# A change to a kernel

A Trainium2 kernel in raw Bass. Each change is traced through the code before it is run; then its result is given, and at the end why.

## The inputs

From the reference program:

~~~python
D_MODEL = 1024
BATCH = 1
SEQ = 512
DEPTH = 1
D_MIX = D_MODEL
RMS_EPS = 1e-6
MLSTM_HEADS = 4
MLSTM_DQK = 128
MLSTM_DV = 128
MLSTM_CHUNK = 64
MLA_HEADS = 4
MLA_Q_RANK = 256
MLA_KV_RANK = 128
MLA_NOPE = 128
MLA_ROPE = 64
MLA_DV = 128
MLA_DQK = MLA_NOPE + MLA_ROPE
ATTN_Q_BLOCK = 128
ROPE_THETA = 10000.0
PEER_HEADS = 8
PEER_N_KEYS = 128
PEER_N_EXPERTS = PEER_N_KEYS * PEER_N_KEYS
PEER_D_KEY = 256
PEER_TOPK = 16
PEER_TOKEN_BLOCK = 128
IN_SPLITS = (
    MLSTM_HEADS * MLSTM_DQK,
    MLSTM_HEADS * MLSTM_DQK,
    MLSTM_HEADS * MLSTM_DV,
    MLSTM_HEADS * MLSTM_DV,
    MLSTM_HEADS,
    MLSTM_HEADS,
    MLA_Q_RANK,
    MLA_KV_RANK,
    MLA_ROPE,
)
D_IN = sum(IN_SPLITS)
kernel_name = 'hybrid_mlstm_mla_peer_layer'
_drawn_inputs = setup_inputs
def setup_inputs(seed: int = 0) -> dict:
    key = jax.random.key(seed)
    ks = jax.random.split(key, 24)
    f32 = jnp.float32
    def normal(k, shape, scale):
        return jax.random.normal(k, shape, f32) * scale
    def gain(k, shape):
        return 1.0 + 0.02 * jax.random.normal(k, shape, f32)
    x = jax.random.normal(ks[0], (BATCH, SEQ, D_MODEL), f32)
    offsets = jax.random.randint(ks[1], (BATCH, 1), 0, 1024, dtype=jnp.int32)
    positions = (offsets + jnp.arange(SEQ, dtype=jnp.int32)[None, :]).astype(jnp.int32)
    return {
        'x': x,
        'positions': positions,
        'attn_norm_g': gain(ks[2], (DEPTH, D_MODEL)),
        'w_in': normal(ks[3], (DEPTH, D_MODEL, D_IN), D_MODEL ** -0.5),
        'b_igate': normal(ks[4], (DEPTH, MLSTM_HEADS), 0.1),
        'b_fgate': jnp.linspace(3.0, 6.0, MLSTM_HEADS, dtype=f32)[None, :] + normal(ks[5], (DEPTH, MLSTM_HEADS), 0.1),
        'mlstm_norm_g': gain(ks[6], (DEPTH, MLSTM_HEADS * MLSTM_DV)),
        'cq_norm_g': gain(ks[7], (DEPTH, MLA_Q_RANK)),
        'w_uq': normal(ks[8], (DEPTH, MLA_Q_RANK, MLA_HEADS * MLA_DQK), MLA_Q_RANK ** -0.5),
        'ckv_norm_g': gain(ks[9], (DEPTH, MLA_KV_RANK)),
        'w_ukv': normal(ks[10], (DEPTH, MLA_KV_RANK, MLA_HEADS * (MLA_NOPE + MLA_DV)), MLA_KV_RANK ** -0.5),
        'q_norm_g': gain(ks[11], (DEPTH, MLA_DQK)),
        'k_norm_g': gain(ks[12], (DEPTH, MLA_DQK)),
        'w_out': normal(ks[13], (DEPTH, D_MIX, D_MODEL), D_MIX ** -0.5),
        'ffn_norm_g': gain(ks[14], (DEPTH, D_MODEL)),
        'peer_w_q': normal(ks[15], (DEPTH, D_MODEL, PEER_HEADS * PEER_D_KEY), D_MODEL ** -0.5),
        'peer_keys_1': normal(ks[16], (DEPTH, PEER_N_KEYS, PEER_D_KEY // 2), (PEER_D_KEY // 2) ** -0.5),
        'peer_keys_2': normal(ks[17], (DEPTH, PEER_N_KEYS, PEER_D_KEY // 2), (PEER_D_KEY // 2) ** -0.5),
        'peer_u': normal(ks[18], (DEPTH, PEER_N_EXPERTS, D_MODEL), D_MODEL ** -0.5),
        'peer_v': normal(ks[19], (DEPTH, PEER_N_EXPERTS, D_MODEL), PEER_HEADS ** -0.5),
    }
def setup_inputs(seed=0):
    import zlib
    import numpy as np
    out = dict(_drawn_inputs(seed))
    spreads = {}
    factors = {'b_igate': 64.0,
     'mlstm_norm_g': 26.317,
     'cq_norm_g': 6.922,
     'ckv_norm_g': 5.536,
     'q_norm_g': 6.882,
     'k_norm_g': 6.886,
     'ffn_norm_g': 8.0}
    for name, (base, spread) in spreads.items():
        noise = np.random.default_rng([zlib.crc32(name.encode()), seed]).standard_normal(out[name].shape)
        drawn = base * np.exp(spread * noise) if base else spread * noise
        out[name] = jnp.asarray(drawn.astype(out[name].dtype))
    for name, factor in factors.items():
        out[name] = (out[name] * factor).astype(out[name].dtype)
    return out
~~~

## The kernel

This version passes the check below. Parts that the changes do not touch are left out, as marked.

~~~python
import itertools
from contextlib import ExitStack
import concourse.bass as bass
import numpy as np
from concourse import mybir
F32 = mybir.dt.float32
F32R = mybir.dt.float32r
I32 = mybir.dt.int32
U32 = mybir.dt.uint32
ALU = mybir.AluOpType
ACT = mybir.ActivationFunctionType
AX_X = mybir.AxisListType.X
P = 128
D = 1024
S = 512
TB = S // P
KD = D // P
H = 4
DH = 128
ROPE = 64
HALF = ROPE // 2
DQK = DH + ROPE
QR, KVR = 256, 128
D_IN = 4 * H * DH + 2 * H + QR + KVR + ROPE
COL_G = 4 * H * DH
NW = D_IN - COL_G
N_Q = 2 * H
N_KV = N_Q + QR
N_KR = N_KV + KVR
UNIT = 2 * DH
UNITS = COL_G // UNIT
EPS = 1e-6
PH = 8
NK = 128
TOPK = 16
NEG = -1e30
LOWEST = -3.0e38
TWO_PI = 2.0 * np.pi
MAGIC = 1.5 * 2.0**23
RUNS = []
# ... lines 41 to 49 left out
CAND = _pos
C_ID, C_IOTA, C_MIN, C_NEG, C_FREQ, C_GQ, C_GK = 0, 128, 256, 384, 512, 544, 736
C_OFF = 928
C_W = 960
PACK = float(2**15)
V_ATT, V_ML, V_CQ, V_CKV, V_BI, V_BF = 0, 8, 12, 14, 15, 16
V_W = 17
E_BLOCKS = NK
GROUP = 4
PAIR = 2 * GROUP
V_RING = 8
GROUPS = E_BLOCKS // GROUP
KEPT = 3
SAVED = E_BLOCKS - KEPT * GROUP
ND = S - P
NE = 32
NA = ND - NE
T1 = P + NE
SLOTS = PH * TOPK
CHUNK = 32
CHUNKS = NA // CHUNK
BATCH = 4
BATCHES = NA // BATCH
PRE_BODY, PRE_TRIPS = 4, 18
MAIN_BODY, MAIN_TRIPS = 8, 6
OH_RING = 4
RING = 4
MAIN_BATCHES = 16
PER_BLOCK = 3 * KD
PER_BATCH = MAIN_BODY * PER_BLOCK // MAIN_BATCHES
BATCHES_IN = [(2 * j, 2 * j + 1) for j in range(MAIN_BODY)]
PRE = PRE_BODY * PRE_TRIPS
POST = PRE + MAIN_BODY * MAIN_TRIPS
POOL_FIRST, SHARE_FROM = 16, 20
Z_BANKS = 2
POST_ADDS = 1
LEAD = 3
assert E_BLOCKS - POST == 2 * RING and PRE_BODY == RING and MAIN_BODY % RING == 0
assert MAIN_BATCHES * MAIN_TRIPS >= BATCHES > MAIN_BATCHES * (MAIN_TRIPS - 1) and MAIN_BATCHES * BATCH == 2 * CHUNK
EXP_TRIP, TRI_TRIP = PRE_TRIPS - 3, PRE_TRIPS - 2
NORM_AT, TAB_AT = 62, 68
SHARED = list(range(SHARE_FROM, POST, 2))
DOTS = [""] * POST + ["aa"] * 4 + [""] * 4
# ... lines 93 to 99 left out
U_DOTS = SLOTS + NE
GATHERS = 2 * U_DOTS
for _n in range(POST + 4, E_BLOCKS):
    DOTS[_n] = "w" * POST_ADDS
ALL_DOTS = "".join(DOTS)
# ... lines 105 to 107 left out
ORDER = [(kind, ALL_DOTS[:x].count(kind)) for x, kind in enumerate(ALL_DOTS)]
def dots_before(n):
    return len("".join(DOTS[:n]))
DOTS_PRE = dots_before(PRE)
GELU_TRIP = 4
ADDS_LEFT = GATHERS - dots_before(E_BLOCKS)
ADD_GROUPS = GROUPS - 2
def adds_of(g):
    return g * ADDS_LEFT // ADD_GROUPS - (g - 1) * ADDS_LEFT // ADD_GROUPS if g <= ADD_GROUPS else 0
assert "b" not in "".join(DOTS[PRE + GELU_TRIP * MAIN_BODY:])
PIECE_SIZE = 1800
CHOOSE_SIZES = (400, 2400, 1000, 3100, 1000, 1900, 600, 3350, 3350, 3350, 3350, 200, 400, 700)
Y_BANKS = (4, 5, 6, 7, 2, 3, 0, 1)
LAG_T, LAG_V = 2, 4
def attention_units():
    return [(h, t) for h in range(H) for t in (0, 1, 2, 3)]
# ... lines 124 to 162 left out
JOBS = front_jobs()
INDEX = {name: n for n, (name, _) in enumerate(JOBS)}
ENGINE_OF = dict(JOBS)
NTH = {name: sum(e == eng for _, e in JOBS[: n + 1]) for n, (name, eng) in enumerate(JOBS)}
D_OFF = [0, 512, 896, 1152]
D_ALL = 1280
MID = 11
WO_AT = 5
LAST_OF_UNIT = [(n, h) for n in ("mq", "mk") for h in (1, 3)] + [(n, i, TB - 1) for n in ("mv", "mo") for i in (0, 1)]
def build(nc, a):
    ctx = ExitStack()
    with ctx:
        base = 16512
        def at(name, kb, shape, dt=F32):
            return nc.alloc_sbuf_tensor_at(name, shape, dt, offset=base + int(kb * 1024))
        def sem(name):
            return ctx.enter_context(nc.semaphore(name))
        fence = ctx.enter_context(nc.sbuf_tensor("whole_sbuf", [P, (212800 // 4)], F32))
        ps = ctx.enter_context(nc.psum_tensor("banks", [P, 8, 512], F32))
# ... lines 182 to 197 left out
        wi_hi = at("wi_hi", 89.5, [P, 2, KD, UNIT], F32R)
        wi_lo = at("wi_lo", 105.5, [P, 2, KD, UNIT], F32R)
# ... lines 200 to 227 left out
        qkT = at("qkT", 65.5, [P, 4, H, S])
# ... lines 229 to 288 left out
        ROW_KB = {kb: at(f"rows_{kb}", kb, [P, D]) for kb in (110, 114, 195, 199, 38, 42, 46, 50, 162, 118, 122, 126, 130, 34, 177)}
        WIDE, MAIN, POST_KB, LATE = (110, 114, 195, 199, 38, 42, 46, 50), (110, 114, 195, 199), (162, 110, 114), (118, 122, 126, 130, 34, 177)
        U_WIDE = DOTS_PRE // len(WIDE) * len(WIDE)
        POST_TURNS = 3
        U_LATE = U_DOTS + POST_TURNS * len(POST_KB)
        U_SLOT = [WIDE[s % len(WIDE)] if s < U_WIDE else MAIN[s % len(MAIN)] if s < U_DOTS
                  else POST_KB[(s - U_DOTS) % len(POST_KB)] if s < U_LATE
                  else (LATE + POST_KB)[(s - U_LATE) % (len(POST_KB) + len(LATE))] for s in range(len(ORDER))]
        U_ROWS = len(WIDE)
        U_NTH = [U_SLOT[:s].count(U_SLOT[s]) for s in range(len(ORDER))]
        U_BEFORE = [max([x for x in range(s) if U_SLOT[x] == U_SLOT[s]], default=None) for s in range(len(ORDER))]
        V_KB = (38, 42, 46, 50, 62, 66, 54, 58)
# ... lines 301 to 308 left out
        w_hi = [at(f"w_hi{q}", kb, [P, GROUP, NA], F32R) for q, kb in enumerate((186, 166))]
        w_lo = [at(f"w_lo{q}", kb, [P, GROUP, NA], F32R) for q, kb in enumerate((191.5, 171.5))]
        yT = at("yT", 86, [P, KD, ND])
        h2_first = ps[:, 2:4, :].rearrange("p b d -> p (b d)")
        act_d = nc.dram_tensor("act_scratch", [E_BLOCKS, P, NA], F32).ap()
        h2x_d = nc.dram_tensor("h2x_scratch", [NE, D], F32).ap()
        gate_d = nc.dram_tensor("gate_scratch", [NK // PAIR, P, CHUNKS, PAIR, CHUNK], F32).ap()
# ... lines 316 to 321 left out
        wihi_ready = sem("wihi_ready")
        wilo_ready = sem("wilo_ready")
        hhi_ready = sem("hhi_ready")
        keys_in = sem("keys_in")
        pos_in = sem("pos_in")
# ... lines 327 to 344 left out
        xT_in = [sem(f"xT_in{k}") for k in range(KD)]
        hlo_ready = sem("hlo_ready")
        rr_ready = sem("rr_ready")
        mqk_scaled = sem("mqk_scaled")
        fabs_ready = sem("fabs_ready")
        ln_ready = sem("ln_ready")
        m_ready = sem("m_ready")
        em_ready = sem("em_ready")
        c_sq = sem("c_sq")
        c_ready = sem("c_ready")
        kr_ready = sem("kr_ready")
        qk_sq = sem("qk_sq")
        ang_ready = sem("ang_ready")
        trig_ready = sem("trig_ready")
        ones_ready = sem("ones_ready")
        dpre_ready = sem("dpre_ready")
        dexp_ready = sem("dexp_ready")
        den_ready = sem("den_ready")
        h_scaled = sem("h_scaled")
        h_sq_ready = sem("h_sq_ready")
        h_root = sem("h_root")
        h_normed = sem("h_normed")
        qk_ready = sem("qk_ready")
        rowmax_ready = sem("rowmax_ready")
        mixed_ready = sem("mixed_ready")
        x2_ready = sem("x2_ready")
        x2_sq = sem("x2_sq")
        h2_ready = sem("h2_ready")
        h2hi_ready = sem("h2hi_ready")
        h2lo_ready = sem("h2lo_ready")
        gate_pre = sem("gate_pre")
        gate_exp = sem("gate_exp")
        tri_ready = sem("tri_ready")
        triT_done = sem("triT_done")
        u_in = [sem(f"u_in{i}") for i in range(4)]
        uhi_ready = sem("uhi_ready")
        ulo_pool = sem("ulo_pool")
        ulo_dve = sem("ulo_dve")
        z_done = sem("z_done")
        act_ready = sem("act_ready")
        act_saved = [sem(f"act_saved{i}") for i in range(RING)]
        oh_ready = sem("oh_ready")
        oh_square = sem("oh_square")
        oh_scalar = sem("oh_scalar")
        tab_ready = sem("tab_ready")
# ... lines 390 to 419 left out
        def bank(job):
            return ps[:, INDEX[job] % 8, :]
        def arrived(eng, job):
            eng.wait_ge(bank_done, INDEX[job] + 1)
        def emptied(eng, job):
            eng.wait_ge(freed[ENGINE_OF[job]], NTH[job])
        def free(ins, job):
            ins.then_inc(freed[ENGINE_OF[job]], 1)
        def gate_bank(b):
            return ps[:, 4 + b % 4, :].rearrange("p (w n) -> p w n", w=BATCH)
        def lo_slot(n):
            return n % 4 if n < POST else n % 2
# ... lines 432 to 446 left out
        def staged_at(b):
            chunk, t0 = divmod(b * BATCH, CHUNK)
            return stage[chunk][:, :, t0:t0 + BATCH]
        block = ctx.enter_context(nc.Block())
        @block.sync
        def _(sp):
            w_v = a["w_in"].rearrange("(k p) n -> p k n", p=P)
            def load_unit(r):
                if r >= 3:
                    sp.wait_ge(wilo_ready, r - 2)
                sp.dma_start(wi_raw[:, r % 3, :, :], w_v[:, :, r * UNIT:(r + 1) * UNIT]).then_inc(wi_in[r % 3], 16)
            load_unit(0)
# ... lines 459 to 491 left out
            def load_u(n, j):
                sp.dma_start(u_raw[:, j % 4, :, :],
                             a["uT"][bass.ds(n, 1)].rearrange("o p k e -> (o p) k e")).then_inc(u_in[j % 4], 16)
# ... lines 495 to 499 left out
            def save_act(n, j):
                sp.wait_ge(act_ready, n + 1)
                sp.dma_start(act_d[bass.ds(n, 1)].rearrange("o p t -> (o p) t"),
                             act_out[:, j % RING, :]).then_inc(act_saved[j % RING], 16)
            def pre(i):
                for j in range(PRE_BODY):
                    n = i * PRE_BODY + j
                    wait_ulo(sp, i, j, PRE_BODY)
                    load_u(n + 4, j)
                    if not (isinstance(n, int) and n < 2):
                        save_act(n - 2, j + 2)
# ... lines 511 to 519 left out
            def save_gates(i, chunk):
                sp.wait_ge(gate_staged, i * MAIN_BATCHES + (chunk + 1) * CHUNK // BATCH)
                sp.dma_start(gate_d[:, :, bass.ds(i * 2 + chunk, 1)].rearrange("g p o n t -> p g (o n t)"),
                             stage[chunk][:].rearrange("p (g n) t -> p g (n t)", n=PAIR)).then_inc(gate_saved[chunk], 16)
            def main(i):
                for j in range(MAIN_BODY):
                    n = i * MAIN_BODY + (PRE + j)
                    wait_ulo(sp, i, PRE + j, MAIN_BODY)
                    load_u(n + 4, j)
                    if not isinstance(n, int) or n - 2 < SAVED:
                        save_act(n - 2, j + 2)
                    if j == MAIN_BODY // 2 + 1:
                        save_gates(i, 0)
                    if j == 1 and not (isinstance(i, int) and i == 0):
                        save_gates(i - 1, 1)
# ... lines 535 to 541 left out
            def load_v(n, x):
                sp.dma_start(v_raw[x][:], a["v"][bass.ds(n, 1)].rearrange("o p d -> (o p) d")
                             ).then_inc(v_in[x], 16)
            def load_act(g, q):
                sp.dma_start(act_in[q][:], act_d[bass.ds(g * GROUP, GROUP)].rearrange("n p t -> p n t")
                             ).then_inc(actg_in[q], 16)
            def load_pair(pair, m):
                sp.dma_start(gate_pairs[m][:].rearrange("p c n t -> p (c n t)"),
                             gate_d[bass.ds(pair, 1)].rearrange("o p c n t -> (o p) (c n t)")
                             ).then_inc(pairs_in[m], 16)
            def half_pair(pair, half):
                return gate_d[pair, :, :, half * GROUP:(half + 1) * GROUP, :].rearrange("p c n t -> p c (n t)")
            def post_load_u(n):
                wait_ulo(sp, 0, n, 1)
                load_u(n + 4, n % 4)
# ... lines 557 to 573 left out
            def second(p, r, pair):
# ... lines 575 to 585 left out
                for j in range(GROUP):
                    b = p * GROUP + (j + V_RING)
                    if isinstance(p, int) and b >= E_BLOCKS:
                        continue
                    sp.wait_ge(v_done, p * GROUP + (j + 1))
                    n = SAVED + b if isinstance(p, int) and b < E_BLOCKS - SAVED else b - (E_BLOCKS - SAVED)
                    load_v(n, r % 2 * GROUP + j)
            for p in range(4):
# ... lines 594 to 606 left out
            sp.wait_ge(out_saved, 16 * 7)
        @block.gpsimd
        def _(pool):
            def split_unit(r):
                pool.wait_ge(wihi_ready, r + 1)
                nc.gpsimd.tensor_tensor(wi_lo[:, r % 2, :, :], wi_raw[:, r % 3, :, :],
                                        wi_hi[:, r % 2, :, :].bitcast(F32), ALU.subtract).then_inc(wilo_ready, 1)
            nc.gpsimd.memset(ones_sq[:], 1.0).then_inc(rr_ready, 1)
            def scale_heads(rows, last):
                emptied(pool, ("rr",))
                emptied(pool, last)
                nc.gpsimd.tensor_tensor(rows[:], rows[:], r_row[:].unsqueeze(1).to_broadcast([P, H, S]), ALU.mult
                                        ).then_inc(mqk_scaled, 1)
            for r in range(6):
                split_unit(r)
                if r == 3:
                    scale_heads(mqT, ("mq", H - 1))
            scale_heads(mkT, ("mk", H - 1))
            pool.wait_ge(kr_ready, 1)
            nc.gpsimd.memset(v_aug[:, :, :, DH:DH + 1], 1.0).then_inc(ones_ready, 1)
            for r in range(6, UNITS):
                split_unit(r)
            def over_width(ap):
                u = ap.rearrange("p (t h) -> p t h", h=H).unsqueeze(3)
                return u.to_broadcast([P, TB, H, DH])
            num = numall[:, :, :, 0:DH]
            emptied(pool, ("num", H - 1, 1))
            pool.wait_ge(den_ready, 1)
            nc.gpsimd.tensor_tensor(num, num, over_width(stat[:, 13, 0:16]), ALU.mult).then_inc(h_scaled, 1)
            pool.wait_ge(h_scaled, 1)
            nc.gpsimd.tensor_tensor(h_sq[:], num, num, ALU.mult).then_inc(h_sq_ready, 1)
            def split_out(k):
                pool.wait_ge(wohi_ready, k + 1)
                nc.gpsimd.tensor_tensor(wo_lo[:, k, :], w_out[:, k, :], wo_hi[k].bitcast(F32),
                                        ALU.subtract).then_inc(wolo_ready, 1)
            for k in range(KD // 2):
                split_out(k)
            pool.wait_ge(h_root, 1)
            nc.gpsimd.tensor_tensor(num, num, over_width(stat[:, 7, 0:16]), ALU.mult).then_inc(h_normed, 1)
            pool.wait_ge(h_normed, 1)
            nc.gpsimd.tensor_tensor(mixed[:, :, 0:H * DH].rearrange("p t (h d) -> p t h d", h=H), num,
                                    og[:].rearrange("p t (h d) -> p t h d", h=H), ALU.mult).then_inc(mixed_ready, 1)
            for k in range(KD // 2, KD):
                split_out(k)
            for h in range(PH):
                pool.wait_ge(wqhi_ready, h + 1)
                nc.gpsimd.tensor_tensor(wq_lo[h % 2][:], wq_raw[h % 3][:], wq_hi[h % 2][:].bitcast(F32),
                                        ALU.subtract).then_inc(wqlo_ready, 1)
            def split_u(n):
                pool.wait_ge(uhi_ready, n + 1)
                if n == 3:
                    arrived(pool, ("qry", PH - 1, 1))
                nc.gpsimd.tensor_tensor(u_lo[:, n % 4, :, :], u_raw[:, n % 4, :, :],
                                        u_hi[:, n % 4, :, :].bitcast(F32), ALU.subtract).then_inc(ulo_pool, 1)
            v_flat = a["v"].rearrange("n p d -> (n p) d")
            def gather_u(s):
                if U_BEFORE[s] is not None:
                    pool.wait_ge(dot_done, U_BEFORE[s] + 1)
                kind, x = ORDER[s]
                if kind == "b" and x == 0:
                    pool.wait_ge(idx1_ready, 1)
                    for y in range(P // NE):
                        nc.gpsimd.dma_start(idx1[y * NE:(y + 1) * NE, :], idx1n[0:NE, y * NE:(y + 1) * NE]
                                            ).then_inc(idx1_in, 16)
                    pool.wait_ge(idx1_in, 16 * (P // NE))
                if s == U_DOTS:
                    pool.wait_ge(gate_saved[1], 16 * (CHUNKS // 2))
                if s == U_LATE:
                    pool.wait_ge(z_done, E_BLOCKS)
                at_x = idx0[:, x:x + 1] if kind in "av" else idx1[:, x:x + 1]
                nc.gpsimd.indirect_dma_start(
                    ROW_KB[U_SLOT[s]][:], None, a["u"] if kind in "ab" else v_flat,
                    bass.IndirectOffsetOnAxis(ap=at_x, axis=0)).then_inc(ug_in[U_SLOT[s]], 16)
            for n in range(POOL_FIRST):
                split_u(n)
            pool.wait_ge(idx_ready, 1)
            s = 0
            for n in range(len(DOTS)):
                while s < len(ORDER) and (U_BEFORE[s] is None or U_BEFORE[s] < dots_before(n)):
                    gather_u(s)
                    s += 1
                if n + 2 in SHARED:
                    pool.wait_ge(share_open, SHARED.index(n + 2) + 1)
                    split_u(n + 2)
            while s < len(ORDER):
# ... lines 692 to 694 left out
        def _(act):
            roots = [0]
            def root(cols):
                roots[0] += 1
                act.wait_ge(var_ready, roots[0])
                nc.scalar.activation(cols, cols, ACT.Sqrt).then_inc(root_ready, 1)
            def copy(out, src):
                return nc.scalar.activation(out, src, ACT.Copy)
            def round_unit(r):
                act.wait_ge(wi_in[r % 3], r // 3 * 16 + 16)
                if r >= 2:
                    arrived(act, LAST_OF_UNIT[r - 2])
                copy(wi_hi[:, r % 2, :, :], wi_raw[:, r % 3, :, :]).then_inc(wihi_ready, 1)
            act.wait_ge(one_ready, 1)
            nc.scalar.activation(stat[:, 15, 31:32], stat[:, 15, 31:32], ACT.Sqrt)
            round_unit(0)
            act.wait_ge(vecs_in, 16)
            for k in range(KD):
                act.wait_ge(xT_in[k], 16)
                nc.scalar.activation(hT_hi[:, k, :], xT[:, k, :], ACT.Copy,
                                     scale=vecs[:, V_ATT + k:V_ATT + k + 1]).then_inc(hhi_ready, 1)
            for t in range(TB):
                act.wait_ge(x_in[t], 16)
# ... lines 718 to 757 left out
            def take_v(i, t):
                j = ("mv", i, t)
                arrived(act, j)
                free(nc.scalar.activation(v_aug[:, t, 2 * i:2 * i + 2, 0:DH],
                                          bank(j)[:, 0:UNIT].rearrange("p (h d) -> p h d", h=2), ACT.Copy,
                                          scale=stat[:, 2, t:t + 1]), j)
# ... lines 764 to 834 left out
            def take_h2(t):
                for i in range(2):
                    j = ("h2T", t, i)
                    arrived(act, j)
                    nc.scalar.activation(h2_hi[:, 4 * i:4 * i + 4, t * P:(t + 1) * P],
                                         bank(j).rearrange("p (k t) -> p k t", k=4), ACT.Copy
                                         ).then_inc(h2hi_ready, 1)
            def round_q(h):
                act.wait_ge(wq_in[h % 3], h // 3 * 16 + 16)
                if h >= 2:
                    arrived(act, ("qry", h - 2, 1))
                copy(wq_hi[h % 2][:], wq_raw[h % 3][:]).then_inc(wqhi_ready, 1)
# ... lines 847 to 862 left out
            def u_arrived(n, j):
                act.wait_ge(u_in[j], n // 4 * 16 + 16 if isinstance(n, int) else (n - j) * 4 + 16)
            def round_u(n, j, first=False):
                u_arrived(n, j % 4)
                if not first:
                    act.wait_ge(z_done, n - 3)
                nc.scalar.activation(u_hi[:, j % 4, :, :], u_raw[:, j % 4, :, :], ACT.Copy).then_inc(uhi_ready, 1)
# ... lines 870 to 885 left out
            nc.scalar.activation(h2_first, h2_nat[:, 0, :], ACT.Copy).then_inc(h2_placed, 1)
            def gelu(n, j, first=False):
                act.wait_ge(z_done, n + 1)
                if isinstance(n, int) and n >= SAVED:
                    nc.scalar.activation(act_kept[:, n - SAVED, :], ps[:, j % Z_BANKS, 0:NA], ACT.Gelu
                                         ).then_inc(act_ready, 1)
                    return
                if not first:
                    act.wait_ge(act_saved[j % RING], (n - j % RING) * (16 // RING))
                nc.scalar.activation(act_out[:, j % RING, :], ps[:, j % Z_BANKS, 0:NA], ACT.Gelu).then_inc(act_ready, 1)
            def trip(i, exp_after=None):
                for j in range(PRE_BODY):
                    n = i * PRE_BODY + j
                    round_u(n + LEAD, j + LEAD, isinstance(n, int) and n + LEAD < RING)
                    gelu(n, j, isinstance(i, int) and i == 0)
                    if j == exp_after:
                        act.wait_ge(gate_pre, TB)
                        nc.scalar.activation(sc_v[:], sc_v[:], ACT.Exp).then_inc(gate_exp, 1)
# ... lines 904 to 910 left out
            act.wait_ge(dot_done, U_WIDE)
            def take_gates(i, b, first):
                act.wait_ge(gate_done, i * MAIN_BATCHES + (b + 1))
                if b * BATCH % CHUNK == 0 and not first:
                    act.wait_ge(gate_saved[b * BATCH // CHUNK], i * 16)
                nc.scalar.activation(staged_at(b), gate_bank(b).rearrange("p w n -> p n w"), ACT.Copy).then_inc(gate_staged, 1)
            def token(i, b, w):
                return i * (MAIN_BATCHES * BATCH) + (b * BATCH + w + NE)
            def one_hot(i, b):
                slot, m = b % OH_RING, i * (MAIN_BATCHES // 2) + (b // 2)
                for w in range(BATCH):
                    at_t = tab[:, 2, bass.ds(token(i, b, w), 1)]
                    nc.scalar.activation(oh2[:, slot, w, :], iota, ACT.Square, bias=at_t, scale=-1.0
                                         ).then_inc(oh_square, 1)
                act.wait_ge(oh_square, m * BATCH + BATCH)
                nc.scalar.activation(oh2[:, slot, :, :], oh2[:, slot, :, :], ACT.Relu, bias=1.0, scale=-1.0
                                     ).then_inc(oh_scalar, 1)
            act.wait_ge(tab_ready, 1)
            one_hot(0, 1)
            def main(i, first=False, last=False):
                for j in range(MAIN_BODY):
                    n = i * MAIN_BODY + (PRE + j)
# ... lines 933 to 948 left out
            def round_v(x, turn):
                act.wait_ge(v_in[x], turn * 16 + 16)
                nc.scalar.activation(v_hi[x][:], v_raw[x][:], ACT.Copy).then_inc(vhi_ready, 1)
            def round_w(g, q, first=False):
                act.wait_ge(w_ready, g + 1)
                if not first:
                    act.wait_ge(v_done, (g - 1) * GROUP)
                nc.scalar.activation(w_hi[q][:], w32[:], ACT.Copy).then_inc(whi_ready, 1)
            def round_group(g, q, turn, first=False):
                round_v(q * GROUP, turn)
                round_w(g, q, first)
                for j in range(1, GROUP):
                    round_v(q * GROUP + j, turn)
# ... lines 962 to 983 left out
        def _(dve):
            steps = [0]
            def step(ins):
                steps[0] += 1
                ins.then_inc(dve_step, 1)
            def settle():
                dve.wait_ge(dve_step, steps[0])
            roots = [0]
            def variance(sums_ap, n, var):
                nc.vector.tensor_scalar(var, sums_ap, 1.0 / n, EPS, ALU.mult, ALU.add).then_inc(var_ready, 1)
            def inverse(var, out):
                roots[0] += 1
                dve.wait_ge(root_ready, roots[0])
                step(nc.vector.reciprocal(out, var))
                settle()
            def inv_root(sums_ap, n, var, out):
                variance(sums_ap, n, var)
                inverse(var, out)
            def bc(ap, axis, n):
                u = ap.unsqueeze(axis)
                shape = list(u.shape)
                shape[axis] = n
                return u.to_broadcast(shape)
            nc.vector.memset(stat[:, 15, 31:32], 1.0).then_inc(one_ready, 1)
            dve.wait_ge(vecs_in, 16)
            for k in range(KD):
                dve.wait_ge(hhi_ready, k + 1)
                nc.vector.scalar_tensor_tensor(
                    out=hT_lo[:, k, :], in0=xT[:, k, :], scalar=vecs[:, V_ATT + k:V_ATT + k + 1],
                    in1=hT_hi[:, k, :].bitcast(F32), op0=ALU.mult, op1=ALU.subtract).then_inc(hlo_ready, 1)
            dve.wait_ge(c_in, 16)
            nc.vector.tensor_copy(c_hi[:], c_raw[:]).then_inc(chi_ready, 1)
# ... lines 1016 to 1217 left out
            def take_h2(t):
                for i in range(2):
                    dve.wait_ge(h2hi_ready, 2 * t + i + 1)
                    part = (slice(None), slice(4 * i, 4 * i + 4), slice(t * P, (t + 1) * P))
                    j = ("h2T", t, i)
                    nc.vector.tensor_tensor(h2_lo[part], bank(j).rearrange("p (k t) -> p k t", k=4),
                                            h2_hi[part].bitcast(F32), ALU.subtract).then_inc(h2lo_ready, 1)
                    dve.wait_ge(h2lo_ready, 2 * t + i + 1)
                    dve.sem_inc(freed["D"], 1)
# ... lines 1227 to 1335 left out
            def split_u(n):
                dve.wait_ge(uhi_ready, n + 1)
                if n >= POST + 2:
                    dve.wait_ge(z_done, n - 1)
                nc.vector.tensor_tensor(u_lo[:, lo_slot(n), :, :], u_raw[:, n % 4, :, :],
                                        u_hi[:, n % 4, :, :].bitcast(F32), ALU.subtract).then_inc(ulo_dve, 1)
# ... lines 1342 to 1371 left out
            def normalise():
                dve.wait_ge(gate_exp, 1)
                step(nc.vector.reduce_sum(sums[:], sc_v[:], axis=AX_X))
                settle()
                step(nc.vector.reciprocal(sums[:], sums[:]))
                settle()
                nc.vector.tensor_tensor(tri[:, :, 0, :].rearrange("p t (h k) -> p t h k", h=PH), sc_v[:, 1:],
                                        bc(sums[:, 1:, :], 3, TOPK), ALU.mult).then_inc(tri_ready, 1)
                step(nc.vector.tensor_tensor(g0[:].rearrange("p (h k) -> p h k", h=PH), sc_v[:, 0],
                                             bc(sums[:, 0, :], 2, TOPK), ALU.mult))
                step(nc.vector.reduce_sum(fold[:], ident.rearrange("p (g t) -> p t g", t=NE), axis=AX_X))
            for _ in choose(0):
                pass
            def splits_and_dots(n):
                if n + 2 in SHARED:
                    nc.vector.memset(opened[:, SHARED.index(n + 2):SHARED.index(n + 2) + 1], 0.0).then_inc(share_open, 1)
                else:
                    split_u(n + 2)
                for _ in DOTS[n]:
                    dot()
# ... lines 1392 to 1408 left out
            def one_hots(n):
                slot = n % OH_RING
                if n >= OH_RING:
                    dve.wait_ge(gate_done, n - (OH_RING - 1))
                t0 = n * BATCH + NE
                if n % 2 == 0:
                    nc.vector.tensor_tensor(oh2[:, slot, :, :], bc(iota, 1, BATCH),
                                            bc(tab[:, 2, t0:t0 + BATCH], 2, NK), ALU.is_equal).then_inc(oh_ready, 1)
                for t in range(t0, t0 + BATCH):
                    w = t - t0
                    nc.vector.tensor_scalar(gate_rows[:, slot, w, :], iota, tab[:, 1, t:t + 1], tab[:, 0, t:t + 1],
                                            ALU.is_equal, ALU.mult).then_inc(oh_ready, 1)
# ... lines 1421 to 1428 left out
            def split_v(b):
                dve.wait_ge(vhi_ready, b + 1)
                x = b % V_RING
                nc.vector.tensor_tensor(v_lo[x][:], v_raw[x][:], v_hi[x][:].bitcast(F32), ALU.subtract
                                        ).then_inc(vlo_ready, 1)
# ... lines 1434 to 1453 left out
            def split_w(g):
                dve.wait_ge(whi_ready, g + 1)
                nc.vector.tensor_tensor(w_lo[g % 2][:], w32[:], w_hi[g % 2][:].bitcast(F32),
                                        ALU.subtract).then_inc(wlo_ready, 1)
            def post_dots(n):
                for _ in DOTS[n]:
                    dot()
# ... lines 1461 to 1484 left out
                def add(x):
                    for _ in range(adds[x]):
                        dot()
# ... lines 1488 to 1505 left out
        def _(pe):
            mm = nc.tensor.matmul
            def start(job):
                n = INDEX[job]
                if n >= 8:
                    emptied(pe, JOBS[n - 8][0])
                return bank(job)
            def done(ins):
                ins.then_inc(bank_done, 1)
            def three_passes(o, lhs, rhs, passes=(0, 1, 2), before=(), each=None):
                for n in passes:
                    x, y = ((0, 0), (0, 1), (1, 0))[n]
                    for at_n, ready, count in before:
                        if at_n == n:
                            pe.wait_ge(ready, count)
                    for k in range(KD):
                        if each is not None and n == 0:
                            pe.wait_ge(each, k + 1)
                        last = mm(o, lhs(x, k), rhs(y, k), start=n == k == 0, stop=n == 2 and k == KD - 1)
                return last
            h_parts = (hT_hi, hT_lo)
            def narrow(t, passes):
                return three_passes(bank(("c", t))[:, 0:NW], lambda x, k: h_parts[x][:, k, t * P:(t + 1) * P],
                                    lambda x, k: (c_hi, c_lo)[x][:, k, :], passes)
            def projected(name, h, passes=(0, 1, 2), before=()):
                r = (0 if name == "mq" else 2) + h // 2
                c0 = h % 2 * DH
                return three_passes(bank((name, h)), lambda x, k: (wi_hi, wi_lo)[x][:, r % 2, k, c0:c0 + DH],
                                    lambda x, k: h_parts[x][:, k, :], passes, before)
            pe.wait_ge(wihi_ready, 1)
            for h in range(2):
                start(("mq", h))
            first = ((hhi_ready, 0), (hlo_ready, 1))
            for n, (ready, x) in enumerate(first):
                for h in range(2):
                    for k in range(KD):
                        if not h:
                            pe.wait_ge(ready, k + 1)
                        mm(bank(("mq", h)), wi_hi[:, 0, k, h * DH:(h + 1) * DH], h_parts[x][:, k, :],
                           start=n == k == 0, stop=False)
            pe.wait_ge(wilo_ready, 1)
            for h in range(2):
                done(projected("mq", h, (2,)))
            pe.wait_ge(chi_ready, 1)
            for t in range(TB):
                start(("c", t))
                narrow(t, (0,))
            pe.wait_ge(clo_ready, 1)
            for t in range(TB):
                done(narrow(t, (1, 2)))
            o = start(("rr",))
            pe.wait_ge(rr_ready, 1 + TB)
            for t in range(TB):
                last = mm(o[:, t * P:(t + 1) * P], ones_sq[:], diag[:, t, :], start=True, stop=True)
            done(last)
            for w, j in enumerate((("gi",), ("gf",))):
                o = start(j)
                emptied(pe, ("c", TB - 1))
                for t in range(TB):
                    last = nc.tensor.transpose(o[0:H, t * P:(t + 1) * P], c_nat[:, t, w * H:(w + 1) * H], ident)
                done(last)
            for w, name in enumerate(("mq", "mk")):
                if w:
                    pe.wait_ge(c_ready, 2)
                    for k in range(3):
                        o = start(("cT", k))
                        for t in range(TB):
                            last = nc.tensor.transpose(o[:, t * P:(t + 1) * P],
                                                       c_nat[:, t, N_Q + k * P:N_Q + (k + 1) * P], ident)
                        done(last)
                for h in range(0 if w else 2, H):
                    pe.wait_ge(wilo_ready, 2 * w + h // 2 + 1)
                    start((name, h))
                    done(projected(name, h))
            pe.wait_ge(wsmall_in, 32)
            emptied(pe, ("cT", 2))
            for t in range(TB):
                for i in range(2):
                    o = start(("q", t, i))
                    for k in range(2):
                        last = mm(o[:, 0:2 * DQK], cT[:, k, t * P:(t + 1) * P],
                                  w_uq[:, k, i * 2 * DQK:(i + 1) * 2 * DQK], start=k == 0, stop=k == 1)
                    done(last)
            for t in range(TB):
                for i in range(2):
                    o = start(("kv", t, i))
                    done(mm(o, cT[:, 2, t * P:(t + 1) * P], w_ukv[:, i * 512:(i + 1) * 512], start=True, stop=True))
            for w, name in enumerate(("mv", "mo")):
                if w:
                    pe.wait_ge(m_ready, 2)
                    pe.wait_ge(em_ready, 1)
                    o = start(("rowT",))
                    for x, row in enumerate((g_u, g_f)):
                        for t in range(TB):
                            last = nc.tensor.transpose(o[:, (x * TB + t) * H:(x * TB + t + 1) * H],
                                                       row[:, t * P:(t + 1) * P], ident[0:H, 0:H])
                    done(last)
                for i in range(2):
                    r = 4 + 2 * w + i
                    pe.wait_ge(wilo_ready, r + 1)
                    for t in range(TB):
                        o = start((name, i, t))
                        done(three_passes(o[:, 0:UNIT], lambda x, k: h_parts[x][:, k, t * P:(t + 1) * P],
                                          lambda x, k: (wi_hi, wi_lo)[x][:, r % 2, k, :]))
            pe.wait_ge(mqk_scaled, 2)
            emptied(pe, ("mv", 1, TB - 1))
            pe.wait_ge(ones_ready, 1)
            for h in range(H + 1):
                if h < H:
                    o = start(("negM", h))
                    done(mm(o, sel[:, h, :], g_i[:], start=True, stop=True))
                    for s in range(TB):
                        o = start(("S", h, s))
                        done(mm(o[:, 0:(TB - s) * P], mkT[:, h, s * P:(s + 1) * P], mqT[:, h, s * P:], start=True,
                                stop=True))
                    pe.wait_ge(qk_ready, 4)
                    src = q_nat if h < 2 else k_nat
                    rows, c0 = (DH, 0) if h % 2 == 0 else (ROPE, DH)
                    for x in range(H):
                        o = start(("qkT", h, x))
                        for t in range(TB):
                            last = nc.tensor.transpose(o[0:rows, t * P:(t + 1) * P], src[:, t, x, c0:c0 + rows],
                                                       ident)
                        done(last)
                if h:
                    emptied(pe, ("S", h - 1, TB - 1))
                    for i in range(2):
                        o = start(("num", h - 1, i))
                        for tt in range(2):
                            t = 2 * i + tt
                            for s in range(t + 1):
                                c0 = D_OFF[s] + (t - s) * P
                                last = mm(o[:, tt * (DH + 1):(tt + 1) * (DH + 1)], sT[:, (h - 1) % 2, c0:c0 + P],
                                          v_aug[:, s, h - 1, :], start=s == 0, stop=s == t)
                        done(last)
            emptied(pe, ("qkT", 3, H - 1))
            units = attention_units()
            for n in range(len(units) + LAG_V):
                if LAG_T <= n < len(units) + LAG_T:
                    h, t = units[n - LAG_T]
                    emptied(pe, ("sc", h, t))
                    o = start(("pT", h, t))
                    for kb in range(t + 1):
                        last = nc.tensor.transpose(o[:, kb * P:(kb + 1) * P],
                                                   p_nat[:, (n - LAG_T) % 3, kb * P:(kb + 1) * P], ident)
                    done(last)
                if n < len(units):
                    h, t = units[n]
                    o = start(("sc", h, t))
                    w = (t + 1) * P
                    mm(o[:, 0:w], qkT[:, 0, h, t * P:w], qkT[:, 2, h, 0:w], start=True, stop=False)
                    done(mm(o[:, 0:w], qkT[0:ROPE, 1, h, t * P:w], qkT[0:ROPE, 3, h, 0:w], start=False, stop=True))
                if n >= LAG_V:
                    h, t = units[n - LAG_V]
                    emptied(pe, ("pT", h, t))
                    o = start(("pv", h, t))
                    for kb in range(t + 1):
                        last = mm(o[:, 0:DH], pT[:, (n - LAG_V) % 3, kb * P:(kb + 1) * P], kv_nat[:, kb, h, 1, :],
                                  start=kb == 0, stop=kb == t)
                    done(last)
            emptied(pe, ("pv", *attention_units()[-1]))
            pe.wait_ge(mixed_ready, 1)
            for k in range(KD):
                o = start(("mT", k))
                for t in range(TB):
                    last = nc.tensor.transpose(o[:, t * P:(t + 1) * P], mixed[:, t, k * P:(k + 1) * P], ident)
                done(last)
            def transpose_h2(t):
                pe.wait_ge(h2_ready, t + 1)
                for i in range(2):
                    o = start(("h2T", t, i))
                    for k in range(4):
                        c0 = (4 * i + k) * P
                        last = nc.tensor.transpose(o[:, k * P:(k + 1) * P], h2_nat[:, H2_SLOT[t], c0:c0 + P], ident)
                    done(last)
            for t in range(TB):
                for i in range(2):
                    if t and i:
                        transpose_h2(t - 1)
                    o = start(("out", t, i))
                    done(three_passes(o, lambda x, k: (mix_hi, mix_lo)[x][:, k, t * P:(t + 1) * P],
                                      lambda x, k: (wo_hi[k], wo_lo[:, k, :])[x][:, i * 512:(i + 1) * 512],
                                      before=[(1, wolo_ready, KD), (2, freed["D"], NTH[("mT", KD - 1)])],
                                      each=mixhi_ready if t == i == 0 else None))
            pe.wait_ge(keys_in, 16)
            def queries(h, s, t0=0, t1=TB):
                pe.wait_ge(wqlo_ready, h + 1)
                o = bank(("qry", h, s))[:, t0 * P:t1 * P]
                pe.wait_ge(h2hi_ready, 2 * t1)
                return three_passes(o, lambda x, k: (wq_hi, wq_lo)[x][h % 2][:, k, s * P:(s + 1) * P],
                                    lambda x, k: (h2_hi, h2_lo)[x][:, k, t0 * P:t1 * P],
                                    before=[(1, h2lo_ready, 2 * t1)])
            start(("qry", 0, 0))
            queries(0, 0, 0, TB - 1)
            transpose_h2(TB - 1)
            done(queries(0, 0, TB - 1))
            start(("qry", 0, 1))
            done(queries(0, 1))
            for h in range(PH):
                if h + 1 < PH:
                    start(("qry", h + 1, 0))
                    done(queries(h + 1, 0))
                emptied(pe, ("qry", h, 1))
                for i in range(2):
# ... lines 1710 to 1717 left out
                if h + 1 < PH:
                    start(("qry", h + 1, 1))
                    done(queries(h + 1, 1))
            def first_product(n, j, i, base, body, lo_ring=4, first=False, between=()):
                pe.wait_ge(uhi_ready, n + 1)
                if not first:
# ... lines 1724 to 1745 left out
            for n in range(TRI_TRIP * PRE_BODY, PRE):
# ... lines 1747 to 1752 left out
                first_product(n, n, 0, n, 1)
            def gate_matrices(i, b, first=False):
                n = i * MAIN_BATCHES + b
                pe.wait_ge(oh_ready, i * (MAIN_BATCHES // 2 * 9) + (b // 2 * 9 + (9 if b % 2 else 5)))
                if b % 2:
                    pe.wait_ge(oh_scalar, i * (MAIN_BATCHES // 2) + (b // 2 + 1))
                if not first:
                    pe.wait_ge(gate_staged, n - 3)
                slot = b % OH_RING
                for w in range(BATCH):
                    last = mm(gate_bank(b)[:, w, :], oh2[:, slot, w, :], gate_rows[:, slot, w, :], start=True, stop=True)
                last.then_inc(gate_done, 1)
            def main(i, first=False, last=False):
                for j in range(MAIN_BODY):
                    between = [((b + 1) * PER_BATCH - 1 - j * PER_BLOCK,
                                lambda b=b: gate_matrices(i, b, first and b < 4))
                               for b in BATCHES_IN[j] if not last or i * MAIN_BATCHES + b < BATCHES]
                    first_product(i * MAIN_BODY + (PRE + j), j, i, PRE + j, MAIN_BODY, between=between)
# ... lines 1771 to 1776 left out
            def turn(half, chunks):
                for c in chunks:
                    pe.wait_ge(yT_ready, max(c + 1, 3 * half + 3))
                    for t in range(3):
                        o = ps[:, Y_BANKS[3 * half + t], c % 4 * P:(c % 4 + 1) * P]
                        end = nc.tensor.transpose(o, yT[:, c, t * P:(t + 1) * P], ident)
                        if c % 4 == 3:
                            end.then_inc(yT_turned, 1)
            def product(b, x, g, q, c, start=False, stop=False):
                ds = slice(c * P, (c + 1) * P)
                y = ps[:, Y_BANKS[c], NE:ND]
                j = x % GROUP
                mm(y, v_hi[x][:, ds], w_hi[q][:, j, :], start=start, stop=False)
                mm(y, v_hi[x][:, ds], w_lo[q][:, j, :], start=False, stop=False)
                return mm(y, v_lo[x][:, ds], w_hi[q][:, j, :], start=False, stop=stop)
            def second(g, q, first=False):
                pe.wait_ge(wlo_ready, g + 1)
                for j in range(GROUP):
                    b, x = g * GROUP + j, q * GROUP + j
                    pe.wait_ge(vlo_ready, b + 1)
                    for c in range(KD):
                        if first and j == 0 and c == 4:
                            pe.wait_ge(dot_done, U_DOTS)
                        if first and j == 0 and c == 6:
                            pe.wait_ge(act_ready, E_BLOCKS)
                        end = product(b, x, g, q, c, start=first and j == 0)
                    end.then_inc(v_done, 1)
            def second_last(g, q):
                pe.wait_ge(wlo_ready, g + 1)
                pe.wait_ge(vlo_ready, (g + 1) * GROUP)
                for c in range(KD):
                    if c == 6:
                        turn(0, range(4))
                    if c == 7:
                        turn(1, (4, 5))
                    for j in range(GROUP):
                        end = product(g * GROUP + j, q * GROUP + j, g, q, c, stop=j == GROUP - 1)
                    end.then_inc(y_done, 1)
                turn(1, (6, 7))
# ... lines 1816 to 1826 left out
def kernel(x, positions, attn_norm_g, w_in, b_igate, b_fgate, mlstm_norm_g, cq_norm_g, w_uq, ckv_norm_g,
# ... lines 1828 to 1832 left out
    def col(v):
        return np.asarray(v).reshape(-1, P).T
    def rows(v):
        return np.broadcast_to(np.asarray(v).reshape(1, -1), (P, np.asarray(v).size))
    r = np.arange(P)
    inv_freq = (np.float32(10000.0) ** (-np.arange(0, ROPE, 2, dtype=np.float32) / np.float32(ROPE)))
    first = np.array([at0 + (a - a0) * n for a0, na, n, at0 in RUNS for a in range(a0, a0 + na)])
    at_pair = (PACK * np.concatenate([first, np.arange(TOPK)])).astype(np.float32)
    consts = np.concatenate([
        np.eye(P, dtype=np.float32),
# ... lines 1843 to 1875 left out
    aps = {k: nc.dram_tensor("in_" + k, v.shape, mybir.dt.from_np(v.dtype), kind="ExternalInput").ap()
           for k, v in arrays.items()}
    aps["out"] = nc.dram_tensor("y", (S, D), mybir.dt.float32, kind="ExternalOutput").ap()
# ... lines 1879 to 1882 left out
~~~

## The check

Each version is built for the chip and then run in the instruction-level simulator with its race detector on. The run must end, and the outputs must be finite and agree with the reference within bounds. A version can fail by a data race, a semaphore race, a deadlock, NaN or inf, wrong values, a read of memory that it has not written, or a refusal by the build. The simulator fills memory that was never written with NaN and refuses most reads of bytes that still belong to an earlier tile.

## Change 1, to the kernel above

~~~diff
--- before.py
+++ after.py
@@ -365,6 +365,7 @@
         h_root = sem("h_root")
         h_normed = sem("h_normed")
         qk_ready = sem("qk_ready")
+        pad_ready = sem("pad_ready")
         rowmax_ready = sem("rowmax_ready")
         mixed_ready = sem("mixed_ready")
         x2_ready = sem("x2_ready")
@@ -630,6 +631,10 @@
                 u = ap.rearrange("p (t h) -> p t h", h=H).unsqueeze(3)
                 return u.to_broadcast([P, TB, H, DH])
             num = numall[:, :, :, 0:DH]
+            arrived(pool, ("mo", 1, TB - 1))
+            for x in (1, 3):
+                nc.gpsimd.memset(qkT[ROPE:P, x, :, :], 0.0).then_inc(pad_ready, 1)
+            pool.wait_ge(pad_ready, 2)
             emptied(pool, ("num", H - 1, 1))
             pool.wait_ge(den_ready, 1)
             nc.gpsimd.tensor_tensor(num, num, over_width(stat[:, 13, 0:16]), ALU.mult).then_inc(h_scaled, 1)
@@ -1535,17 +1540,18 @@
             pe.wait_ge(wihi_ready, 1)
             for h in range(2):
                 start(("mq", h))
-            first = ((hhi_ready, 0), (hlo_ready, 1))
-            for n, (ready, x) in enumerate(first):
+            first = ((hhi_ready, 0, wi_hi), (hhi_ready, 0, wi_lo), (hlo_ready, 1, wi_hi))
+            for n, (ready, x, wi) in enumerate(first):
+                if n == 1:
+                    pe.wait_ge(wilo_ready, 1)
                 for h in range(2):
                     for k in range(KD):
                         if not h:
                             pe.wait_ge(ready, k + 1)
-                        mm(bank(("mq", h)), wi_hi[:, 0, k, h * DH:(h + 1) * DH], h_parts[x][:, k, :],
-                           start=n == k == 0, stop=False)
-            pe.wait_ge(wilo_ready, 1)
-            for h in range(2):
-                done(projected("mq", h, (2,)))
+                        last = mm(bank(("mq", h)), wi[:, 0, k, h * DH:(h + 1) * DH], h_parts[x][:, k, :],
+                                  start=n == k == 0, stop=n == 2 and k == KD - 1)
+                    if n == 2:
+                        done(last)
             pe.wait_ge(chi_ready, 1)
             for t in range(TB):
                 start(("c", t))
@@ -1639,6 +1645,7 @@
                                           v_aug[:, s, h - 1, :], start=s == 0, stop=s == t)
                         done(last)
             emptied(pe, ("qkT", 3, H - 1))
+            pe.wait_ge(pad_ready, 2)
             units = attention_units()
             for n in range(len(units) + LAG_V):
                 if LAG_T <= n < len(units) + LAG_T:
@@ -1654,7 +1661,7 @@
                     o = start(("sc", h, t))
                     w = (t + 1) * P
                     mm(o[:, 0:w], qkT[:, 0, h, t * P:w], qkT[:, 2, h, 0:w], start=True, stop=False)
-                    done(mm(o[:, 0:w], qkT[0:ROPE, 1, h, t * P:w], qkT[0:ROPE, 3, h, 0:w], start=False, stop=True))
+                    done(mm(o[:, 0:w], qkT[:, 1, h, t * P:w], qkT[:, 3, h, 0:w], start=False, stop=True))
                 if n >= LAG_V:
                     h, t = units[n - LAG_V]
                     emptied(pe, ("pT", h, t))
~~~

### Trace

1. The hunks, in order.
   - (a) Adds a semaphore `pad_ready`.
   - (b) Pool waits for job `("mo", 1, 3)`, zeroes `qkT[64:128, 1]` and `qkT[64:128, 3]`, each with one increment of `pad_ready`, then waits for 2.
   - (c) The opening `mq` matmuls run as three inline passes: wi_hi·h_hi, wi_lo·h_hi, wi_hi·h_lo. `wilo_ready` is awaited before the second pass; `done` is issued in the third.
   - (d) PE waits for `pad_ready` 2 before attention.
   - (e) The second score matmul contracts 128 partitions instead of 64.

2. Hunk (a): `pad_ready` is raised only by the two Pool memsets, from 0 to 2, and both waits ask for 2. No clear or reuse of it appears. Neither wait can be met by one memset alone. The total number of semaphores cannot be formed because parts of the list are left out; one is added.

3. Hunk (b), addresses. `qkT` starts at 65.5 KB with shape [P, 4, 4, 512] in fp32, so each index takes 8 KiB: x=0 is 65.5 to 73.5, x=1 is 73.5 to 81.5, x=2 is 81.5 to 89.5, x=3 is 89.5 to 97.5. `wi_hi` starts at 89.5 with 2 slots of 8·256·4 = 8 KiB. So `qkT[:, 3]` is exactly `wi_hi` slot 0. The address of `wi_raw` is left out; its three slots take 24 KiB and may be the space from 65.5.

4. Does the x=3 memset overwrite weights still being read? Slot 0 holds units 0, 2, 4, 6. Unit 6 serves `("mo", 0, t)`, since r = 4 + 2w + i = 6. PE issues unit 7, `("mo", 1, t)`, afterwards, and the Pool waits for `bank_done` of its last tile. The skill page on TensorE states that matmuls start and complete in program order, and the increment rides on the last matmul, so all reads of slot 0 are over. ACT wrote slot 0 for unit 6 before `wihi_ready` 7, which Pool had awaited in `split_unit(6)`. Pool's own read of it ended before `wilo_ready` 7, which PE awaited before `("mo", 0, 0)`. Every tenant access is thus behind the memset's wait.

5. Is the x=1 range safe, if `wi_raw` slot 1 (unit 7, 7 % 3 = 1) lies there? The DMA load is awaited by `round_unit(7)`, that copy raises `wihi_ready` to 8, Pool waits for 8, and `split_unit(7)` raises `wilo_ready` to 8. PE waits `wilo_ready, r + 1` = 8 before `("mo", 1, 0)`. Hence `bank_done` covers the DMA, the ACT read and the Pool read. The GPSIMD caution about cores not being ordered does not bite, because completion of the subtraction is already implied. Other allocations in lines 200-227 and 229-288 are left out; no printed tenant of this range is alive then.

6. Could the new Pool wait deadlock? Before it, Pool has already issued all eight splits, both `scale_heads` and `ones_ready`. PE reaches `("mo", 1, 3)` after `m_ready` 2, `em_ready` 1, `wilo_ready` 8 and emptied banks. The next Pool products, `h_scaled` onward, previously waited for `("num", 3, 1)`, a later PE job, so nothing that PE needs for `mo` can come from them. The name is valid: `LAST_OF_UNIT` contains `("mo", 1, 3)`. The order of jobs in `front_jobs` is partly left out, but PE's order of `done` calls is unchanged.

7. Is the memset erased, or does it erase data? `qkT` receives transposes with `rows, c0 = (DH, 0) if h % 2 == 0 else (ROPE, DH)`: h=1 and h=3 make 64 rows, for indices 1 and 3. The evacuating lines are left out, but PE writes only bank rows 0:64 there. The memset covers 64:128, disjoint from the useful rows, so it may run beside the evacuation. Operand rules: GpSimd writes SBUF, fp32, through dim 0 from partition 64, with 4·512 elements per partition inside index x.

8. Hunk (c), values. For each h the nine-part product keeps the same three terms: 24 matmuls into bank `("mq", h)`. `start` is true only at n = k = 0, once per bank, and the two jobs have different banks (INDEX % 8), so one clear does not touch the other's bits. `stop` is at n=2, k=7. Trip n=0: h=0 waits `hhi_ready` 1 to 8, h=1 needs no repeat. Trip n=1: `wilo_ready` 1, then `wi_lo[:, 0]` against `hT_hi`. Trip n=2: `hlo_ready` 1 to 8, then `wi_hi` against `hT_lo`. Only the fp32 summation order differs.

9. Does completion of `mq` still protect slot 0 of the weights? `round_unit(2)` waits for `LAST_OF_UNIT[0]` = `("mq", 1)`. Its `done` is now on n=2, h=1, k=7, the final read of `wi_hi` slot 0; the `wi_lo` reads come earlier in program order. `split_unit(2)` follows `wihi_ready` 3, hence the same event. Increments still go h=0, h=1, and then `c`.

10. Does the earlier `wilo_ready` wait stall anyone? `split_unit(0)` needs only `wihi_ready` 1 and the `ones_sq` memset before it. ACT's `round_unit(0)` precedes its `hT_hi` copies, and DVE makes `hT_lo` independently of PE. The wait ends. `narrow` with `hT_lo` still follows `hlo_ready` 8, already seen.

11. Hunks (d) and (e). PE waits 2 before the first `sc`, after `emptied(pe, ("qkT", 3, H - 1))`. The Pool memsets depend on `mo` alone, long before, so no cycle forms. Both operands are now [128, ≤128] and [128, w ≤ 512] fp32, output at most one bank. For unit (0,0): rows 64:128 of both are zero and contribute 0·0; for (3,3), columns 384:512 of x=1 and 0:512 of x=3 lie inside the zeroed range. All heads are covered by `qkT[ROPE:P, x, :, :]`. No NaN or old weight remains under either operand.

12. Do later tenants of these bytes race with the wider reads? The extra rows are read by the same matmul that already raised `done` for `sc`, so a tenant waiting on that job or any later PE job is behind them. `yT` at 86 KB belongs to the much later expert phase.

13. Weighing: the riskiest new access is the memset of `qkT[64:128, 3]` over `wi_hi` slot 0, closed by `arrived(pool, ("mo", 1, TB - 1))`; its reader is closed by `pe.wait_ge(pad_ready, 2)`. What remains is an unseen tenant of the upper partitions and a rounding shift from the new pass order, both slight. The forecast is that the version should pass.

Verdict before the run: it passes the check (chance of passing: 88 in 100).

### Result

The version passed the check.

## Why change 1 passed

A near version failed with a data race:

~~~text
RaceCondition: Serialization hazard (Pool instruction with Q7 core 0 writing SBUF partitions 64-79 then Pool instruction with Q7 core 4 writing SBUF partitions 64-79): the earlier instruction is Pool instruction #19 and engine Pool is only synchronized with Pool instructions through #17 when the current instruction issues; two Q7 cores both reading, or both writing, the same 16 SBUF partitions at the same time can corrupt data and hang the Pool engine (seen on trn2 hardware). Make the Pool engine wait for the earlier instruction's completion before it issues the current one.
Earlier instruction:
[cut]
~~~

From that version to this one:

~~~diff
--- before.py
+++ after.py
@@ -635,4 +635,5 @@
             for x in (1, 3):
                 nc.gpsimd.memset(qkT[ROPE:P, x, :, :], 0.0).then_inc(pad_ready, 1)
+            pool.wait_ge(pad_ready, 2)
             emptied(pool, ("num", H - 1, 1))
             pool.wait_ge(den_ready, 1)
~~~

The easiest place to break is between the two Pool memsets and the next Pool product. `nc.gpsimd.memset(qkT[ROPE:P, x, :, :], 0.0)` starts at partition 64, so its Q7 core 0 writes partitions 64-79. The following `tensor_tensor(num, num, ...)` starts at partition 0, so there core 4 writes 64-79.

`pool.wait_ge(pad_ready, 2)` keeps them apart: both memsets have completed before the product issues. Without it, `emptied(pool, ("num", H - 1, 1))` and `den_ready` show nothing about the memsets, since PE awaits `pad_ready` only after the `num` matmuls.

The near version lacks exactly that Pool wait. Its message reports core 0, then core 4, on partitions 64-79, with Pool synchronized through #17 while the earlier instruction is #19. The pair is likely the second memset and the first `num` product; the message as cut does not name them.

The rule comes from the message: two Q7 cores must not both write the same 16 partitions at once. It applies even though `qkT` and `numall` are different buffers. The Trainium skill's GPSIMD page adds that consecutive Pool instructions are no barrier between cores. On the other side, `arrived(pool, ("mo", 1, TB - 1))` implies that `split_unit(7)`, through `wilo_ready` 8, is complete before the memsets. Chip behaviour of this version: not run.

The trace in hindsight. The forecast was right, but its deciding reason was incomplete. Steps 4 and 5 rightly order the memsets behind the weights and `split_unit(7)`. No step examines the memsets against the next Pool product; step 2 notes only that both waits ask for 2, and step 13 credits `arrived(...)` and PE's wait, not the Pool wait that the near version lacked.

Step 8 is false in "nine-part product": there are three passes, of 8 matmuls each, 24 per head.

The pass reports no conflict in this run from the left-out tenants of `qkT` or from the new rounding order. Steps 5, 7 and 12 leaned on left-out lines for `wi_raw`, the evacuation and later tenants.

To carry over. When a Pool instruction is added whose operand starts at a partition other than 0, look for Pool instructions that touch the same partitions through different Q7 cores, even in other buffers. Check that the earlier ones are known to be complete before Pool issues the added one, and that Pool waits for the added one to complete before it issues the later ones.
